# A change to a kernel

A Trainium2 kernel in Tile. Each change is traced through the code before it is run; then its result is given, and at the end why.

## The inputs

From the reference program:

~~~python
D_MODEL = 1024
BATCH = 1
SEQ = 512
DEPTH = 1
N_MIXERS = 4
QBLOCK = 128
NORM_EPS = 1e-6
NEG_BIG = -1e30
F32 = jnp.float32
DA_HEADS = 8
DA_HEAD_DIM = 64
DA_IN_WIDTH = 3 * DA_HEADS * 2 * DA_HEAD_DIM
NSA_HEADS = 16
NSA_KV_GROUPS = 2
NSA_HEAD_DIM = 64
NSA_QBLOCK = 64
CMP_BLOCK = 32
CMP_STRIDE = 16
CMP_HIDDEN = 256
SEL_BLOCK = 64
N_SELECT = 8
WINDOW = 512
NSA_IN_WIDTH = NSA_HEADS * NSA_HEAD_DIM + 6 * NSA_KV_GROUPS * NSA_HEAD_DIM + 3 * NSA_HEADS
GDN_HEADS = 8
GDN_HEAD_DIM = 128
GDN_CHUNK = 64
GDN_IN_WIDTH = 4 * GDN_HEADS * GDN_HEAD_DIM + 2 * GDN_HEADS
CONV_WIDTH = 4
LRU_WIDTH = D_MODEL
LRU_BLOCKS = 4
LRU_C = 8.0
N_GROUPS = 4
EXPERTS_PER_GROUP = 4
N_EXPERTS = N_GROUPS * EXPERTS_PER_GROUP
TOP_K_IN_GROUP = 2
D_EXPERT = 512
CTX_LEN = 256
GRID_W = 64
F_WIDTH = D_MODEL // 2
F_GROUPS = 4
F_GROUP_DIM = F_WIDTH // F_GROUPS
HEAD_DIM = 64
NA_WIDTH = D_MODEL - F_WIDTH
NA_HEADS = NA_WIDTH // HEAD_DIM
MIX_WIDTH = F_WIDTH + NA_WIDTH
WIN_ROWS_MAX = 8
def setup_inputs(seed=0):
    out = dict(first_inputs(seed))
    for name, value in second_inputs(seed + 1).items():
        if name != "x":
            out[name + "_2"] = value
    return out
def setup_inputs(seed=0):
    import zlib
    import numpy as np
    out = dict(_drawn_inputs(seed))
    spreads = {}
    factors = {'norm_ffn': 2.993,
     'da_q_norm': 4.668,
     'da_k_norm': 3.983,
     'da_lambda_q1': 2.874,
     'da_lambda_k2': 7.724,
     'da_subln': 3.412,
     'moe_b_group': 4.564,
     'moe_b_router': 8.0,
     'ctx_2': 2.855,
     'norm_g_2': 7.559,
     'b_ada_2': 3.702,
     'q_norm_g_2': 8.0,
     'k_norm_g_2': 8.0,
     'rel_bias_2': 40.174}
    for name, (base, spread) in spreads.items():
        noise = np.random.default_rng([zlib.crc32(name.encode()), seed]).standard_normal(out[name].shape)
        drawn = base * np.exp(spread * noise) if base else spread * noise
        out[name] = jnp.asarray(drawn.astype(out[name].dtype))
    for name, factor in factors.items():
        out[name] = (out[name] * factor).astype(out[name].dtype)
    return out
~~~

## The kernel

This version passes the check below. Parts that the changes do not touch are left out, as marked.

~~~python
import math
from contextlib import ExitStack
import numpy as np
import concourse.bass as bass
import concourse.tile as tile
from concourse import mybir
from concourse._compat import with_exitstack
F16 = mybir.dt.float16
F32 = mybir.dt.float32
I32 = mybir.dt.int32
AF = mybir.ActivationFunctionType
ALU = mybir.AluOpType
AX = mybir.AxisListType
PSUM = bass.MemoryType.PSUM
DRAM = bass.MemoryType.DRAM
P = 128
T = 512
D = 1024
NT = 4
KD = 8
EPS = 1e-6
NEG = -1e30
SW = 256.0
NE = 16
CAP = 96
NHALF = 257
def _table(items):
    t, n = {}, 0
    for name, w in items:
        t[name] = (n, n + w)
        n += w
    return t, n
COLS, NSMALL = _table((("qg", 1), ("kg", 1), ("subln", 1), ("q2g", 1), ("k2g", 1), ("g2", 8), ("cx", 8), ("cc", 8),
                       ("bada", 24), ("lam", 256), ("rb", 20), ("wr", 160), ("gffn", 8)))
CC, NCST = _table((("ident", 128), ("tri", 128), ("iota", CAP), ("tokid", 4), ("g16", NE), ("e96", NE), ("sel", 2),
                   ("hs", 8)))
MASTER0 = 256.0
def _consts():
    c = np.zeros((P, NCST), np.float32)
    def put(name, a):
        c[:, CC[name][0]:CC[name][1]] = np.broadcast_to(np.asarray(a, np.float32), (P, CC[name][1] - CC[name][0]))
    p = np.arange(P)[:, None]
    m = np.arange(512)[None, :] - 384 - p
    master = np.where(m > 0, NEG, MASTER0 * m).astype(np.float32)
    masks = np.zeros((P, 3, 256), np.float32)
    cc = np.arange(P) // 8
    kcw = np.arange(256) // 8
    for v, t in enumerate((0, 1, 3)):
        qc = 16 * t + cc[:, None]
        kc = 16 * t - 8 + kcw[None, :]
        cs = np.clip(qc - 8, 0, 48)
        ok = (kc >= cs) & (kc < cs + 16) & (kc >= 0) & (kc < 64)
        masks[:, v] = np.where(ok, 0.0, NEG)
    put("ident", np.eye(P))
    put("tri", p < np.arange(P)[None, :])
    put("iota", np.arange(CAP) - 4096)
    put("tokid", p + 128 * np.arange(4)[None, :])
    put("g16", np.arange(NE))
    put("e96", np.arange(NE) * CAP)
    put("sel", p % 32 == np.arange(2)[None, :])
    put("hs", 2.0 ** -np.arange(1, 9) / MASTER0)
    i = np.arange(256)
    half = (i % 4) * 64 + i // 4
    ls = np.append(half, 256)
    ang = 2 * np.pi * ((half[:, None] * ls[None, :]) % T) / T
    cs = np.concatenate([np.cos(ang), -np.sin(ang[:, :256])], 1)
    cs = cs.reshape(2, P, 513).transpose(1, 0, 2).reshape(P, 1026)
    nyq = np.cos(np.pi * ls)[None, :]
    d = np.arange(P)
    ang = 2 * np.pi * ((d[:, None] * d[None, :]) % P) / P
    cs128 = np.concatenate([np.cos(ang), np.sin(ang)], 1)
    f = np.float32
    return {"cst": c, "master": master, "mask": masks.reshape(P, 768), "dft": cs.astype(f), "nyq": nyq.astype(f),
            "dfg": cs128.astype(f)}
def _window(rel):
    q = np.arange(P)
    k = np.arange(256)
    dr = k[None, :] % 8 - q[:, None] % 8 + 7
    dc = np.clip(k[None, :] // 8 - 8 - q[:, None] // 8, -15, 15) + 15
    return rel[:, dr, dc].transpose(1, 0, 2).reshape(P, 8 * 256)
@with_exitstack
def block_kernel(ctx: ExitStack, tc: tile.TileContext, a, out, dbg=None):
    nc = tc.nc
    const = ctx.enter_context(tc.tile_pool(name="const", bufs=1))
    big = ctx.enter_context(tc.tile_pool(name="big", bufs=1))
    wk = ctx.enter_context(tc.tile_pool(name="wk", bufs=1))
    tiny = ctx.enter_context(tc.tile_pool(name="tiny", bufs=3))
    psm = ctx.enter_context(tc.tile_pool(name="psm", bufs=4, space=PSUM))
    pst = ctx.enter_context(tc.tile_pool(name="pst", bufs=2, space=PSUM))
    pss = ctx.enter_context(tc.tile_pool(name="pss", bufs=2, space=PSUM))
    dram = ctx.enter_context(tc.tile_pool(name="dram", bufs=1, space=DRAM))
    def bank(kind, name):
        return {"mm": psm, "tp": pst, "sc": pss}[kind].tile([P, 512], F32, tag=kind, name=name)
    def slot(name):
        return big.tile([P, 4096], F32, tag="slot", bufs=6, name=name)
    def xslot(name):
        return big.tile([P, 4096], F32, tag="x", name=name)
    def w4(name, dt=F32):
        t = wk.tile([P, D], F32, tag="w4", bufs=5, name=name)
        return t if dt == F32 else t.bitcast(dt)
    def w2(name):
        return wk.tile([P, 512], F32, tag="w2", bufs=5, name=name)
    def sqt(name):
        return wk.tile([P, 512], F32, tag="sq", bufs=2, name=name)
    def h15(name):
        return wk.tile([P, 768], F16, tag="h15", bufs=5, name=name)
    def mm(o, lhsT, rhs, start, stop):
        nc.tensor.matmul(o, lhsT=lhsT, rhs=rhs, start=start, stop=stop)
    def mm3(o, lh, ll, rh, rl, first, last):
        mm(o, lh, rh, first, False)
        mm(o, lh, rl, False, False)
        mm(o, ll, rh, False, last)
    def stt(o, in0, sc, in1, op0=ALU.mult, op1=ALU.add):
        return nc.vector.scalar_tensor_tensor(o, in0, sc, in1, op0=op0, op1=op1)
    def hilo(h, l, src, scale=1.0):
        nc.scalar.activation(h, src, AF.Copy, scale=scale)
        if isinstance(scale, float) and scale == 1.0:
            return nc.vector.tensor_tensor(l, src, h, op=ALU.subtract)
        return stt(l, src, scale, h, op1=ALU.subtract)
    x_in = xslot("x_in").rearrange("p (t d) -> p t d", t=NT)
    cst = const.tile([P, NCST], F32, name="cst")
    gmixB = w4("gmixB")
    sm = const.tile([P, NSMALL], F32, name="sm")
    nc.sync.dma_start(x_in[:, 0, :], a["x"][0:P, :])
    nc.sync.dma_start(gmixB, a["norm_mix"].partition_broadcast(P))
    nc.sync.dma_start(cst, a["cst"])
    for t in range(1, NT):
        nc.sync.dma_start(x_in[:, t, :], a["x"][t * P:(t + 1) * P, :])
    def S(name, i=0, n=1):
        lo = COLS[name][0]
        return sm[:, lo + i:lo + i + n]
    def K(name, i=0, n=None):
        lo, hi = CC[name]
        return cst[:, lo + i:(hi if n is None else lo + i + n)]
    ident = K("ident")
    mhalf = const.tile([P, 8], F32, name="mhalf")
    nc.gpsimd.memset(mhalf, -0.5)
    def load(src, name, width=4096, parts=1, q=None):
        t = slot(name)
        v = t[:, :width].rearrange("p (k n) -> p k n", k=src.shape[1])
        n = src.shape[1] // parts
        for i in range(parts):
            (q or nc.sync).dma_start(v[:, i * n:(i + 1) * n], src[:, i * n:(i + 1) * n])
        return t
    def cols(w, c):
        return w[:, c * 512:(c + 1) * 512].rearrange("(k p) n -> p k n", p=P)
    def rsqrt(ss, n, mult, eps, name):
        u = tiny.tile([P, n], F32, tag=f"rs{n}", name=name + "u")
        nc.vector.tensor_scalar(u, ss, mult, eps, op0=ALU.mult, op1=ALU.add)
        r = tiny.tile([P, n], F32, tag=f"rr{n}", name=name + "r")
        nc.gpsimd.tensor_tensor(r, u, mhalf[:, :n], op=ALU.pow)
        return r
    def row_rstd(src, name):
        ss = tiny.tile([P, 1], F32, tag="ss", name=name + "ss")
        junk = sqt(name + "j").bitcast(F16)
        nc.scalar.activation(junk, src, AF.Square, accum_out=ss)
        return rsqrt(ss, 1, 1.0 / D, EPS, name)
    def transpose_to(o, in_, n=P):
        nc.tensor.transpose(o, in_, ident[:n, :n])
    def flip_rows(src, h, l, t, nm, scale):
        for g in range(2):
            pt = bank("tp", f"{nm}{t}{g}")
            for k in range(4):
                transpose_to(pt[:, k * P:(k + 1) * P], src[:, (g * 4 + k) * P:(g * 4 + k + 1) * P])
            o = (slice(None), slice(g * 4, g * 4 + 4), slice(t * P, (t + 1) * P))
            hilo(h[o], l[o], pt.rearrange("p (k t) -> p k t", k=4), scale)
    class Fill:
        def __init__(self, gen, total):
            self.gen, self.total, self.done, self.live = gen, total, 0, True
        def step(self, n=1):
            for _ in range(n):
                if self.live:
                    try:
                        next(self.gen)
                        self.done += 1
                    except StopIteration:
                        self.live = False
        def upto(self, frac):
            while self.live and self.done < frac * self.total:
                self.step()
        def drain(self):
            while self.live:
                self.step()
    def run_all(*gens):
        for g in gens:
            for _ in g:
                pass
    class Weights:
        def __init__(self, src, name, scale=SW, parts=1, pieces=4, width=4096, dst=None, q=None):
            self.r = load(src, name, width, parts, q)
            self.s = dst
            self.name, self.scale, self.pieces, self.width, self.i = name, scale, pieces, width, 0
        def piece(self, n=1):
            for _ in range(n):
                if self.i == self.pieces:
                    return
                if self.s is None:
                    self.s = big.tile([P, 2, 4096], F16, tag="spl", bufs=2, name=self.name + "s")
                w = self.width // self.pieces
                c = slice(self.i * w, (self.i + 1) * w)
                hilo(self.s[:, 0, c], self.s[:, 1, c], self.r[:, c], self.scale)
                self.i += 1
        @property
        def w(self):
            self.piece(self.pieces)
            v = self.s.rearrange("p v (k n) -> p v k n", n=512)
            return v[:, 0], v[:, 1]
    DQ = 1.0 / (64.0 * SW)
    def heads_norm(ps, o, name, desc):
        sq = sqt(name + "sq")
        nc.scalar.activation(sq, ps, AF.Square)
        ss = tiny.tile([P, 8], F32, tag="ss8", name=name + "ss8")
        nc.vector.reduce_sum(ss, sq.rearrange("p (h d) -> p h d", d=64), axis=AX.X)
        r = rsqrt(ss, 8, 1.0 / 64, EPS / (desc * desc), name)
        nc.vector.tensor_tensor(o.rearrange("p (h d) -> p h d", d=64), ps.rearrange("p (h d) -> p h d", d=64),
                                r[:, :, None].to_broadcast([P, 8, 64]), op=ALU.mult)
    def pairs_T(nats, gain, th, tl, name):
        n = len(nats) * P
        for j in range(4):
            pt = bank("tp", f"{name}p{j}")
            for t, nat in enumerate(nats):
                transpose_to(pt[:, t * P:(t + 1) * P], nat[:, j * P:(j + 1) * P])
            hilo(th[:, j, :n], tl[:, j, :n], pt[:, :n], gain(j))
            yield
    def project(ah, al, t, w, name, kk=range(KD), every=KD):
        ps = bank("mm", name)
        s = slice(t * P, (t + 1) * P)
        for i, k in enumerate(kk):
            mm3(ps, ah[:, k, s], al[:, k, s], w[0][:, k, :], w[1][:, k, :], k == kk[0], k == kk[-1])
            if i % every == every - 1 and k != kk[-1]:
                yield
        return ps
    def proj_heads(ah, al, n, w, gain, th, tl, desc, nm, nxt, every, late):
        nats = []
        for t in range(n):
            if t % 2 == 0:
                pair = w4(f"{nm}nat{t}")
            nat = pair[:, (t % 2) * 512:(t % 2) * 512 + 512]
            ps = yield from project(ah, al, t, w.w, f"{nm}{t}", every=every)
            if t == 0 and late:
                yield from late.pop()
            heads_norm(ps, nat, f"{nm}{t}", desc)
            if nxt:
                nxt.piece(-(-4 // n))
            nats.append(nat)
            yield
        late.append(pairs_T(nats, gain, th, tl, nm))
    def proj_plain(ah, al, n, w, evac, nm, nxt, every, late):
        for t in range(n):
            ps = yield from project(ah, al, t, w.w, f"{nm}{t}", every=every)
            if t == 0 and late:
                yield from late.pop()
            evac(t, ps)
            if nxt:
                nxt.piece(-(-4 // n))
            yield
    hT = slot("hT").bitcast(F16).rearrange("p (v k t) -> p v k t", v=2, k=KD)
    hTh, hTl = hT[:, 0], hT[:, 1]
    W = {}
    W["q0"] = Weights(cols(a["da_w_in"], 0), "wq0", parts=4)
    nc.sync.dma_start(sm, a["small"])
    W["k0"] = Weights(cols(a["da_w_in"], 2), "wk0")
    for t in range(NT):
        r = row_rstd(x_in[:, t, :], f"n{t}")
        stt(x_in[:, t, :], x_in[:, t, :], r, gmixB, op1=ALU.mult)
        if t > 0:
            flip_rows(x_in[:, t - 1, :], hTh, hTl, t - 1, "hp", 64.0)
        if t == 2:
            W["q0"].piece(2)
    flip_rows(x_in[:, NT - 1, :], hTh, hTl, NT - 1, "hp", 64.0)
    W["q0"].piece(2)
    lp = const.tile([P, 2], F32, name="lp")
    lj = const.tile([P, 64], F32, name="lj")
    for i in range(2):
        nc.vector.tensor_tensor_reduce(out=lj, in0=S("lam", 128 * i, 64), in1=S("lam", 128 * i + 64, 64), scale=1.0,
                                       scalar=0.0, op0=ALU.mult, op1=ALU.add, accum_out=lp[:, i:i + 1])
    le = const.tile([P, 2], F32, name="le")
    nc.scalar.activation(le, lp, AF.Exp)
    lam = const.tile([P, 1], F32, name="lam")
    lt = const.tile([P, 1], F32, name="lt")
    nc.vector.tensor_sub(lt, le[:, 0:1], le[:, 1:2])
    nc.vector.tensor_scalar(lam, lt, 0.2, -1.0, op0=ALU.add, op1=ALU.mult)
    gq = const.tile([P, 8], F32, name="gq")
    gk = const.tile([P, 8], F32, name="gk")
    for h in range(8):
        up = -((2 - h) // 2)
        nc.vector.tensor_scalar_mul(gq[:, h:h + 1], S("qg"), 16.0 * 2.0 ** up)
        nc.vector.tensor_scalar_mul(gk[:, h:h + 1], S("kg"), 16.0 * 2.0 ** (h - 2 - up))
    g2 = const.tile([P, 2], F32, name="g2s")
    nc.vector.tensor_scalar_mul(g2, S("q2g", 0, 2), 16.0)
    wog = const.tile([P, 1], F32, name="wog")
    nc.vector.tensor_scalar_mul(wog, S("subln"), 0.8 * SW)
    tri = const.tile([P, P], F16, name="tri")
    nc.vector.tensor_copy(tri, K("tri"))
    ones = const.tile([P, P], F16, name="ones")
    nc.gpsimd.memset(ones, 1.0)
    tokid = const.tile([P, 4], F16, name="tokid")
    nc.vector.tensor_copy(tokid, K("tokid"))
    misc = const.tile([P, 1152], F32, tag="misc", name="misc_a")
    master = misc[:, :512]
    nc.gpsimd.dma_start(master, a["master"])
    wrg = const.tile([P, KD, 20], F32, name="wrg")
    nc.vector.tensor_tensor(wrg, S("wr", 0, 160).rearrange("p (k n) -> p k n", k=KD),
                            S("gffn", 0, 8)[:, :, None].to_broadcast([P, KD, 20]), op=ALU.mult)
    vx = xslot("v01").bitcast(F16).rearrange("p (f v t n) -> p f v t n", f=2, v=2, t=NT)
    QK = [None, None]
    def proj_qkv(hf, every, nxt):
        late = []
        qk = QK[hf]
        vh, vl = vx[:, hf, 0], vx[:, hf, 1]
        W[f"v{hf}"] = Weights(cols(a["da_w_in"], 4 + hf), f"wv{hf}")
        yield from proj_heads(hTh, hTl, NT, W[f"q{hf}"], lambda j: gq[:, hf * 4 + j:hf * 4 + j + 1], qk[:, 0], qk[:, 1], DQ,
                              f"q{hf}", W[f"k{hf}"], every, late)
        if hf == 0:
            W["q1"] = Weights(cols(a["da_w_in"], 1), "wq1")
        yield from proj_heads(hTh, hTl, NT, W[f"k{hf}"], lambda j: gk[:, hf * 4 + j:hf * 4 + j + 1], qk[:, 2], qk[:, 3], DQ,
                              f"k{hf}", W[f"v{hf}"], every, late)
        if hf == 0:
            W["k1"] = Weights(cols(a["da_w_in"], 3), "wk1")
        def evac(t, ps):
            hilo(vh[:, t, :], vl[:, t, :], ps, 1.0 / SW)
        yield from proj_plain(hTh, hTl, NT, W[f"v{hf}"], evac, f"v{hf}", nxt, every, late)
    def qkslot(hf):
        QK[hf] = slot(f"qk{hf}").bitcast(F16).rearrange("p (v j t) -> p v j t", v=4, j=4)
    def attention(hf, fill):
        qh, ql, kh, kl = (QK[hf][:, i] for i in range(4))
        vh, vl = vx[:, hf, 0], vx[:, hf, 1]
        steps = [(h, i) for h in range(4) for i in range(NT)]
        st = {}
        pos = {}
        sums_h = {}
        def scores(h, i):
            n = P * (i + 1)
            nm = f"{hf * 4 + h}{i}"
            pscs = [bank("sc", f"s{nm}{c}") for c in range(2)]
            for step in range(3):
                for c in range(2):
                    r = slice(c * 64, c * 64 + 64)
                    A = (qh, qh, ql)[step]
                    B = (kh, kl, kh)[step]
                    mm(pscs[c][:, :n], A[r, h, i * P:(i + 1) * P], B[r, h, :n], step == 0, step == 2)
            st[h, i] = pscs
        def soft1(h, i):
# ... lines 344 to 347 left out
            if i == 0:
                sums_h[h] = tiny.tile([P, 2, 4], F32, tag="sums", name="sums" + nm)
            sums = sums_h[h]
            pex = []
            for c, ps in enumerate(st[h, i]):
                z = w2(f"z{nm}{c}")
                mx = tiny.tile([P, 1], F32, tag="mx", name=f"mx{nm}{c}")
                nc.vector.tensor_tensor_reduce(out=z[:, :n], in0=ps[:, :n], in1=master[:, 384 - P * i:],
                                               scale=1.0, scalar=-3e38, op0=ALU.add, op1=ALU.max, accum_out=mx)
                nmx = tiny.tile([P, 1], F32, tag="nmx", name=f"nmx{nm}{c}")
# ... lines 358 to 361 left out
        def soft2(h, i):
            n = P * (i + 1)
            nm = f"{hf * 4 + h}{i}"
            pex, sums = st[h, i], sums_h[h]
            rho = tiny.tile([P, 1], F32, tag="rho", name="rho" + nm)
            nc.vector.reciprocal(rho, sums[:, 1, i:i + 1])
            nc.vector.tensor_scalar(rho, rho, sums[:, 0, i:i + 1], lam, op0=ALU.mult, op1=ALU.mult)
            stt(pex[0][:, :n], pex[1][:, :n], rho, pex[0][:, :n])
            st[h, i] = pex[0]
        def flip(h, i):
            n = P * (i + 1)
            nm = f"{hf * 4 + h}{i}"
            pd = st[h, i]
            pt = bank("tp", "pt" + nm)
            for b in range(i + 1):
                transpose_to(pt[:, b * P:(b + 1) * P], pd[:, b * P:(b + 1) * P])
            pth, ptl = h15("pth" + nm), h15("ptl" + nm)
            hilo(pth[:, :n], ptl[:, :n], pt[:, :n], 256.0)
            st[h, i] = (pth, ptl)
        def values(h, i):
            if i == 0:
                pos[h] = bank("mm", f"o{hf * 4 + h}")
            pth, ptl = st.pop((h, i))
            hs = slice(h * P, (h + 1) * P)
            for b in range(i + 1):
                bs = slice(b * P, (b + 1) * P)
                mm3(pos[h][:, i * P:(i + 1) * P], pth[:, bs], ptl[:, bs], vh[:, b, hs], vl[:, b, hs], b == 0, b == i)
        def norm_o(h):
# ... lines 390 to 393 left out
            ss = tiny.tile([P, 4], F32, tag="oss", name=f"oss{head}")
            nc.vector.reduce_sum(ss, sq.rearrange("p (h d) -> p h d", d=P), axis=AX.X)
            ep = tiny.tile([P, 4], F32, tag="oep", name=f"oep{head}")
# ... lines 397 to 401 left out
        def scale_o(h):
            head = hf * 4 + h
            po, r = pos[h]
            on = w2(f"on{head}")
            nc.vector.tensor_tensor(on.rearrange("p (h d) -> p h d", d=P), po.rearrange("p (h d) -> p h d", d=P),
                                    r[:, :, None].to_broadcast([P, 4, P]), op=ALU.mult)
            pos[h] = on
        def flip_o(h):
            head = hf * 4 + h
            on = pos.pop(h)
            pt = bank("tp", f"ot{head}")
            for i in range(NT):
                transpose_to(pt[:, i * P:(i + 1) * P], on[:, i * P:(i + 1) * P])
            hilo(oTh[:, head, :].rearrange("p (c r) -> p c r", r=8), oTl[:, head, :].rearrange("p (c r) -> p c r", r=8),
                 pt.rearrange("p (r c) -> p c r", r=8))
# ... lines 417 to 439 left out
    qkslot(1)
    oT = slot("oT").bitcast(F16).rearrange("p (v k t) -> p v k t", v=2, k=KD)
    oTh, oTl = oT[:, 0], oT[:, 1]
    W["q1"].piece(4)
    attention(0, Fill(proj_qkv(1, 2, None), 56))
    csil = const.tile([P, KD, 32], F32, name="csil")
# ... lines 446 to 448 left out
    mod = const.tile([P, 24, 2], F32, name="mod")
    aff = const.tile([P, 2, KD], F32, name="aff")
    def modulation(n):
        r = load(cols(a["w_ada"], n), f"ada{n}").rearrange("p (k n) -> p k n", k=KD)
        yield
        ps = bank("mm", f"adap{n}")
# ... lines 455 to 469 left out
    XP = slot("XP").rearrange("p (t d) -> p t d", t=NT)
    cnT = const.tile([P, 4096], F16, tag="late", name="cnT")
    cnh, cnl = (cnT[:, i * 2048:(i + 1) * 2048].rearrange("p (k t) -> p k t", k=KD) for i in range(2))
    def out_rows(t, c, half):
        ps = bank("sc" if half and c else "mm", f"y{half}{t}{c}")
        s = slice(t * P, (t + 1) * P)
        cs = slice(c * 512, (c + 1) * 512)
        wh, wl = (v.rearrange("p (k c) n -> p k c n", c=2) for v in ws[half].w)
        for k in range(4):
            mm3(ps, oTh[:, half * 4 + k, s], oTl[:, half * 4 + k, s], wh[:, k, c, :], wl[:, k, c, :], k == 0, k == 3)
            if half == 0 and k == 1:
                yield
        stt(XP[:, t, cs], ps, 1.0 / (64.0 * SW), XP[:, t, cs])
        yield
# ... lines 484 to 502 left out
    def spread(col, o, nm):
        for c in range(2):
            ps = bank("mm", f"{nm}{c}")
            for q in range(4):
                mm(ps[:, q * P:(q + 1) * P], col(c * 4 + q).to_broadcast([P, P]), ident, True, True)
            nc.scalar.activation(o[:, c * 512:(c + 1) * 512], ps, AF.Copy)
            yield
    def wout(i):
        return Weights(a["da_w_out"][i * 512:(i + 1) * 512].rearrange("(k p) n -> p k n", p=P), f"wo{i}", wog)
    EW = []
    def eload():
        n = len(EW)
        if n < 3 * NE:
            e, j = divmod(n, 3)
            nm = ("w_gate", "w_up", "w_down")[j]
            EW.append(Weights(a[nm][e].rearrange("(k p) n -> p k n", p=P), f"{nm}{e}", dst=sdown if j == 2 else None))
    def behind():
        ada = {n: modulation(n) for n in range(6)}
# ... lines 521 to 543 left out
    attention(1, Fill(behind(), 44))
    sdown = xslot("sdown").bitcast(F16).rearrange("p (v n) -> p v n", v=2)
    gainB = w4("gainB")
    nc.gpsimd.dma_start(gainB, a["norm_ffn"].partition_broadcast(P))
    xs_d = dram.tile([T, D], F32, name="xs_d")
    y_d = dram.tile([NE * CAP, D], F32, name="y_d")
# ... lines 550 to 552 left out
    def row_norm(t):
        rs[t] = row_rstd(XP[:, t, :], f"m{t}")
    def scaled_rows(t):
        xs = w4(f"xs{t}")
        stt(xs, XP[:, t, :], rs[t], gainB, op1=ALU.mult)
        nc.gpsimd.dma_start(xs_d[t * P:(t + 1) * P, :], xs)
    def flip_x(t, g):
        if g == 0:
            xTs[t] = w4(f"xT{t}").rearrange("p (k t) -> p k t", k=KD)
        pt = bank("tp", f"xTp{t}{g}")
        for k in range(4):
            transpose_to(pt[:, k * P:(k + 1) * P], XP[:, t, (g * 4 + k) * P:(g * 4 + k + 1) * P])
        o, i = xTs[t][:, g * 4:g * 4 + 4, :], pt.rearrange("p (k t) -> p k t", k=4)
        if g == 0:
            nc.scalar.activation(o, i, AF.Copy)
        else:
            nc.vector.tensor_copy(o, i)
    def logits(t):
        for k in range(KD):
            mm(lgp[:, t * 20:(t + 1) * 20], xTs[t][:, k, :], wrg[:, k, :], k == 0, k == KD - 1)
# ... lines 573 to 594 left out
    mk = const.tile([P, 1152], F32, tag="misc", name="misc_m")
    off = [0]
    def t3(shape, dt=F32):
        n = int(np.prod(shape))
        v = mk[:, off[0]:off[0] + n]
        off[0] += n
        if dt != F32:
            v = v.bitcast(dt)[:, :n]
        if len(shape) > 1:
            names = "abcd"[:len(shape)]
            v = v.rearrange(f"p ({' '.join(names)}) -> p {' '.join(names)}", **{c: s for c, s in zip(names, shape)})
        return v
# ... lines 607 to 609 left out
    def biased(t):
        stt(lg[:, t, :], lgp[:, t * 20:(t + 1) * 20], rs[t], S("rb", 0, 20))
# ... lines 612 to 625 left out
    def first_max(v, n, oh):
        m = t3([4])
        nc.vector.reduce_max(m, v, axis=AX.X)
        nc.vector.tensor_tensor(oh, v, m[:, :, None].to_broadcast([P, 4, n]), op=ALU.is_ge)
        stt(oh, oh, -64.0, K("g16", 0, n)[:, None, :].to_broadcast([P, 4, n]))
        i = t3([4])
        nc.vector.tensor_reduce(i, oh, axis=AX.X, op=ALU.min)
        nc.vector.tensor_tensor(oh, oh, i[:, :, None].to_broadcast([P, 4, n]), op=ALU.is_equal)
        return m, oh
# ... lines 635 to 640 left out
    OH = t3([2, 4, NE])
# ... lines 642 to 644 left out
    m2, o2 = first_max(les2, NE, OH[:, 1])
    A16 = t3([4, NE], F16)
    nc.vector.tensor_tensor(A16, o1, o2, op=ALU.add)
    pk = bank("sc", "pk")
# ... lines 649 to 660 left out
    def slots_of(e):
        se = h15(f"se{e}")[:, :4 * CAP].rearrange("p (t c) -> p t c", t=4)
        nc.vector.tensor_tensor(se, rkm[:, :, e:e + 1].to_broadcast([P, 4, CAP]),
                                K("iota")[:, None, :].to_broadcast([P, 4, CAP]), op=ALU.is_equal)
        pi = bank("tp", f"pi{e}")
        for t in range(NT):
            mm(pi[:CAP, :1], se[:, t, :], tokid[:, t:t + 1], t == 0, t == NT - 1)
        return nc.vector.tensor_copy(ix[:CAP, e:e + 1], pi[:CAP, :1])
    DG = 1.0 / (64.0 * SW)
    HS = 16.0
    W4 = 4 * CAP
    xgs, ht, psg = {}, {}, {}
    def gather(e):
        xg = w4(f"xg{e}")
        nc.gpsimd.indirect_dma_start(out=xg[:CAP, :], out_offset=None, in_=xs_d[:, :],
                                     in_offset=bass.IndirectOffsetOnAxis(ap=ix[:CAP, e:e + 1], axis=0))
        xgs[e] = xg
    def flip_tokens(e):
        xg = xgs[e]
        h, l = h15(f"xgh{e}"), h15(f"xgl{e}")
        for g in range(2):
            pt = bank("tp", f"xgp{e}{g}")
            for k in range(4):
                transpose_to(pt[:, k * CAP:(k + 1) * CAP], xg[:CAP, (g * 4 + k) * P:(g * 4 + k + 1) * P], CAP)
            last = hilo(h[:, g * W4:(g + 1) * W4], l[:, g * W4:(g + 1) * W4], pt[:, :W4], 64.0)
        xgs[e] = [v.rearrange("p (k t) -> p k t", k=KD) for v in (h, l)]
        return last
# ... lines 688 to 701 left out
    def silu(e):
        sg = w2(f"sg{e}")
        nc.scalar.activation(sg[:, :W4], psg[e, 0][:, :W4], AF.Silu, scale=DG)
        ht[e] = sg
    def gated(e):
        sg = ht[e]
        stt(sg[:, :W4], psg[e, 1][:, :W4], DG * HS, sg[:, :W4], op1=ALU.mult)
        hx = h15(f"hx{e}")
        hilo(hx[:, :W4], hx[:, W4:], sg[:, :W4])
        ht[e] = hx
# ... lines 712 to 768 left out
    for e in range(NE):
# ... lines 770 to 778 left out
        else:
            W["k"] = Weights(cols(a["w_in"], 3), "bk")
            W["v"] = Weights(cols(a["w_in"], 4), "bv")
        nxt = EW[3 * e + 3] if e + 1 < NE else None
        if e > 0:
# ... lines 784 to 792 left out
    with tc.If(most > CAP):
# ... lines 794 to 798 left out
        y2_d = dram.tile([CAP, D], F32, name="y2_d")
        rr, rw, ri, xix = t3([4]), t3([4]), t3([4], I32), t3([1], I32)
        with tc.For_i(1, (T + CAP - 1) // CAP, 1):
            nc.vector.tensor_scalar(rj, rj, -float(CAP), None, op0=ALU.add)
            with tc.For_i(0, NE, 1) as e:
# ... lines 804 to 820 left out
                for j, nm in enumerate(("w_gate", "w_up")):
                    r = slot("x" + nm).rearrange("p (k n) -> p k n", k=KD)
                    nc.sync.dma_start(r, a[nm][bass.ds(e, 1)].rearrange("o (k p) n -> p (o k) n", p=P))
                    ps = bank("mm", f"xgu{j}")
# ... lines 825 to 830 left out
                nc.vector.tensor_tensor(sg[:, :W4], pgu[1][:, :W4], sg[:, :W4], op=ALU.mult)
                r = slot("xw_down").rearrange("p (k n) -> p k n", k=4)
                nc.sync.dma_start(r, a["w_down"][bass.ds(e, 1)].rearrange("o (k p) n -> p (o k) n", p=P))
                y = w4("xy")
# ... lines 835 to 850 left out
                for v in (rj, w16):
                    nc.vector.tensor_copy(tmp, v)
                    nc.vector.tensor_copy(v[:, :, :NE - 1], tmp[:, :, 1:])
                    nc.vector.tensor_copy(v[:, :, NE - 1:], tmp[:, :, :1])
    yg = [slot(f"yg{i}").rearrange("p (t d) -> p t d", t=NT) for i in range(2)]
    def fetch(t):
        for j in range(2):
            nc.gpsimd.indirect_dma_start(out=yg[j][:, t, :], out_offset=None, in_=y_d[:, :],
                                         in_offset=bass.IndirectOffsetOnAxis(ap=posi[:, j, t:t + 1], axis=0))
    def combined(t):
        for j in range(2):
            stt(XP[:, t, :], yg[j][:, t, :], wmain[:, j, t:t + 1], XP[:, t, :])
    if dbg == "x2":
# ... lines 864 to 869 left out
        return
    kvc = slot("kvc")
    kvc16 = kvc[:, :2048].bitcast(F16)
    kch, kcl = (kvc16[:, i * 1024:(i + 1) * 1024].rearrange("p (j t) -> p j t", j=4) for i in range(2))
    vch, vcl = (kvc16[:, 2048 + i * 1024:2048 + (i + 1) * 1024].rearrange("p (t n) -> p t n", t=2) for i in range(2))
    AB = [w4(f"AB{i}") for i in range(2)]
    xnT = slot("xnT").bitcast(F16).rearrange("p (v k t) -> p v k t", v=2, k=KD)
    xh, xl = xnT[:, 0], xnT[:, 1]
    xr = {}
    rr = {}
    def row_scale(t):
        rr[t] = row_rstd(XP[:, t, :], f"xn{t}")
    def row_affine(t):
        x = w4(f"xr{t}")
        stt(x, XP[:, t, :], rr[t], AB[0], op1=ALU.mult)
        nc.gpsimd.tensor_tensor(x, x, AB[1], op=ALU.add)
        xr[t] = x
    def row_flip(t):
        flip_rows(xr[t], xh, xl, t, "xnp", 16.0)
    def evac_vc(t, ps):
        hilo(vch[:, t, :], vcl[:, t, :], ps, 1.0 / SW)
    late = []
    cps = {}
    def project_c(nm, t):
        ps = bank("mm", f"{nm}{t}")
        w = W[nm[0]].w
        s = slice(t * P, (t + 1) * P)
        for k in range(KD):
            mm3(ps, cnh[:, k, s], cnl[:, k, s], w[0][:, k, :], w[1][:, k, :], k == 0, k == KD - 1)
        cps[nm, t] = ps
    def load_bias(j):
        nb = lc[:, 1024:1536]
        nc.gpsimd.dma_start(nb, a["nbias"][:, j * 512:(j + 1) * 512])
        nc.gpsimd.tensor_scalar(nb, nb, 2048.0, None, op0=ALU.mult)
    late = []
    with tc.manual_schedule():
        gated(NE - 1)
        W["k"].piece(1)
        down(NE - 1, W["k"])
        W["k"].piece(1)
        for t in range(NT):
            fetch(t)
        W["v"].piece(2)
        run_all(spread(lambda k: aff[:, 0, k:k + 1], AB[0], "aB"))
        W["v"].piece(1)
        run_all(spread(lambda k: mod[:, k, 0:1], AB[1], "bB"))
        W["v"].piece(1)
        project_c("kc", 0)
        project_c("kc", 1)
        project_c("vc", 0)
        combined(0)
        row_scale(0)
        combined(1)
        row_affine(0)
        row_scale(1)
        combined(2)
        row_affine(1)
        row_flip(0)
        row_scale(2)
        evac_vc(0, cps["vc", 0])
        project_c("vc", 1)
        combined(3)
        row_scale(3)
        W["q"] = Weights(cols(a["w_in"], 2), "bq", q=nc.scalar)
        row_affine(2)
        row_flip(1)
        evac_vc(1, cps["vc", 1])
        row_affine(3)
        cnat = w4("kcnat")
        heads_norm(cps["kc", 0], cnat[:, :512], "kc0", D2)
        row_flip(2)
        heads_norm(cps["kc", 1], cnat[:, 512:], "kc1", D2)
        row_flip(3)
        maskb = const.tile([P, 1152], F32, tag="misc", name="misc_b")
        mask = maskb[:, :768]
        nc.sync.dma_start(mask, a["mask"])
        lc = const.tile([P, 2048], F32, tag="late", name="late_b")
        nbm = [lc[:, i * 512:(i + 1) * 512] for i in range(2)]
        for t in nbm:
            nc.gpsimd.memset(t[:, 256:], 0.0)
        load_bias(0)
    late.append(pairs_T([cnat[:, :512], cnat[:, 512:]], lambda j: g2[:, 1:2], kch, kcl, "kc"))
    qkx = slot("qkx").bitcast(F16).rearrange("p (v j t) -> p v j t", v=4, j=4)
    qxh, qxl, kxh, kxl = (qkx[:, i] for i in range(4))
    run_all(proj_heads(xh, xl, NT, W["k"], lambda j: g2[:, 1:2], kxh, kxl, D2, "kx", None, KD, late))
    W["ng"] = Weights(cols(a["w_in"], 5), "ngw")
    ngv = slot("ngv")
    ng = ngv[:, :2048].rearrange("p (t n) -> p t n", t=NT)
    vx16 = ngv[:, 2048:].bitcast(F16).rearrange("p (v t n) -> p v t n", v=2, t=NT)
    vxh, vxl = vx16[:, 0], vx16[:, 1]
    VT = [[(0, 448, 64), (64, 0, 64)]] + [[(0, 64 + 128 * i, 128)] for i in range(3)]
    for b in range(4):
        ps = bank("mm", f"vx{b}")
        vw = W["v"].w
        for k in range(KD):
            for o, s0, n in VT[b]:
                s = slice(s0, s0 + n)
                mm3(ps[o:o + n, :], xh[:, k, s], xl[:, k, s], vw[0][:, k, :], vw[1][:, k, :], k == 0, k == KD - 1)
        if b == 0:
            run_all(late.pop())
        hilo(vxh[:, b, :], vxl[:, b, :], ps, 1.0 / SW)
        W["q"].piece()
    W["f"] = Weights(cols(a["w_in"], 0), "bf")
    run_all(proj_heads(xh, xl, NT, W["q"], lambda j: g2[:, 0:1], qxh, qxl, D2, "qx", W["ng"], KD, late))
    for t in range(NT):
        s = slice(t * P, (t + 1) * P)
        ps = bank("mm", f"ng{t}")
        gw = W["ng"].w
        for k in range(KD):
            mm3(ps, xh[:, k, s], xl[:, k, s], gw[0][:, k, :], gw[1][:, k, :], k == 0, k == KD - 1)
        if t == 0:
            run_all(late.pop())
        W["f"].piece()
        nc.scalar.activation(ng[:, t, :], ps, AF.Silu, scale=D2)
    cT = xslot("cT").bitcast(F16).rearrange("p (v k t) -> p v k t", v=2, k=KD)
    cTh, cTl = cT[:, 0], cT[:, 1]
    dfg = lc[:, 1536:1792].bitcast(F16).rearrange("p (v n) -> p v n", v=2)
    yT = kvc[:, 2048:].bitcast(F16).rearrange("p (v g t) -> p v g t", v=2, g=4)
    SC = 1.0 / 65536.0
    def fourier():
        dft = w2("dft")[:, :256]
        nc.gpsimd.dma_start(dft, a["dfg"])
        hilo(dfg[:, 0], dfg[:, 1], dft, 1024.0)
        abh, abl = (w4(f"ab{i}", F16).rearrange("p (s g c) -> p s g c", s=2, g=4) for i in range(2))
        cr = load(a["dft"].rearrange("p (s n) -> p s n", s=2), "dftr", 1026)
        fw = W["f"].w
        fold, nyps = {}, {}
        nyh, nyl = lc[0:1, 1792:].bitcast(F16), maskb[0:1, 768:1024].bitcast(F16)
        def first(g):
            fh, fl = fold[g]
            ps = bank("mm", f"ab{g}")
            for s in range(2):
                for q in range(2):
                    cs = slice(q * 256 + s * P, q * 256 + (s + 1) * P)
                    ds_ = slice(q * P, (q + 1) * P)
                    mm3(ps[:, s * 256 + q * P:s * 256 + (q + 1) * P], fh[:, cs], fl[:, cs], dfg[:, 0, ds_], dfg[:, 1, ds_],
                        True, True)
            nyp = bank("tp", f"nyp{g}")
            mm3(nyp[0:1, :P], fh[:, 512:513], fl[:, 512:513], dfg[:, 0, :P], dfg[:, 1, :P], True, True)
            yield
            hilo(abh[:, :, g, :], abl[:, :, g, :], ps.rearrange("p (s c) -> p s c", s=2), 1.0 / 4096.0)
            hilo(nyh[:, g * P:(g + 1) * P], nyl[:, g * P:(g + 1) * P], nyp[0:1, :P], 1.0 / 4096.0)
            yield
        for g in range(4):
            ps = bank("mm", f"u{g}")
            gs = slice(g * P, (g + 1) * P)
            for k in range(KD):
                mm3(ps, fw[0][:, k, gs], fw[1][:, k, gs], xh[:, k, :], xl[:, k, :], k == 0, k == KD - 1)
                if k % 2:
                    yield
            ut = w4(f"u{g}")
            u = ut[:, :512]
            nc.scalar.activation(u, ps, AF.Copy, scale=1.0 / SW)
            if g > 0:
                yield from first(g - 1)
            uv = u.rearrange("p (c r) -> p c r", r=8)
            f = w4(f"f{g}")
            for s, op in enumerate((ALU.add, ALU.subtract)):
                fv = f[:, s * 256:(s + 1) * 256].rearrange("p (c r) -> p c r", r=4)
                nc.vector.tensor_tensor(fv[:, 1:], uv[:, 1:, 0:4], uv[:, 63:0:-1, 7:3:-1], op=op)
                nc.vector.tensor_tensor(fv[:, 0, 1:4], uv[:, 0, 1:4], uv[:, 0, 7:4:-1], op=op)
            nc.vector.tensor_copy(f[:, 0:1], u[:, 0:1])
            nc.vector.memset(f[:, 256:257], 0.0)
            nc.vector.tensor_copy(f[:, 512:513], u[:, 4:5])
            fold[g] = h15(f"fh{g}")[:, :513], h15(f"fl{g}")[:, :513]
            hilo(*fold[g], f[:, :513])
            yield
        W["fg"] = Weights(cols(a["w_in"], 1), "fgw")
        yield from first(3)
        cw = big.tile([P, 2, 4096], F16, tag="spl", bufs=2, name="dfts")
        hilo(cw[:, 0, :1026], cw[:, 1, :1026], cr[:, :1026], 1024.0)
        cwh, cwl = (cw[:, i, :1026].rearrange("p (s n) -> p s n", s=2) for i in range(2))
        nyq = w2("nyq")[0:1, :257]
        nc.gpsimd.dma_start(nyq, a["nyq"])
        nys = const.tile([1, 257], F16, name="nys")
        nc.vector.tensor_scalar(nys, nyq, 1024.0, None, op0=ALU.mult)
        for g in range(4):
            pp_, pq = bank("mm", f"yp{g}"), bank("mm", f"yq{g}")
            for s in range(2):
                mm3(pp_[:, :257], abh[:, s, g, :P], abl[:, s, g, :P], cwh[:, s, :257], cwl[:, s, :257], s == 0, False)
                mm3(pq[:, :256], abh[:, s, g, P:], abl[:, s, g, P:], cwh[:, s, 257:], cwl[:, s, 257:], s == 0, s == 1)
            gs = slice(g * P, (g + 1) * P)
            mm(pp_[:, :257], nyh[:, gs], nys, False, False)
            mm(pp_[:, :257], nyl[:, gs], nys, False, True)
            yield
            t = w4(f"yt{g}")
            q, yv = t[:, :256], t[:, 512:]
            nc.scalar.activation(q, pq[:, :256], AF.Copy, scale=SC)
            qv = q.rearrange("p (c r) -> p c r", r=4)
            pv = pp_[:, :256].rearrange("p (c r) -> p c r", r=4)
            y8 = yv.rearrange("p (c r) -> p c r", r=8)
            stt(y8[:, :, 0:4], pv, SC, qv)
            stt(y8[:, 63:0:-1, 7:3:-1], pv[:, 1:], SC, qv[:, 1:], op1=ALU.subtract)
            stt(y8[:, 0, 7:4:-1], pv[:, 0, 1:4], SC, qv[:, 0, 1:4], op1=ALU.subtract)
            nc.vector.tensor_scalar(yv[:, 4:5], pp_[:, 256:257], SC, None, op0=ALU.mult)
            hilo(yT[:, 0, g, :], yT[:, 1, g, :], yv)
            W["fg"].piece()
            yield
        f4 = Weights(a["w_four"].rearrange("(k p) n -> p k n", p=P), "wfour", width=2048)
        W["o0"] = Weights(cols(a["w_out"], 0), "bo0")
        fos = {}
        def fouriered(t):
            s = slice(t * P, (t + 1) * P)
            ps = bank("mm", f"fo{t}")
            for g in range(4):
                mm3(ps, yT[:, 0, g, s], yT[:, 1, g, s], f4.w[0][:, g, :], f4.w[1][:, g, :], g == 0, g == 3)
            yield
            fg = fos[t]
            stt(fg[:, 512:], ps, D2, fg[:, :512], op1=ALU.mult)
            yield
            pt = bank("tp", f"fT{t}")
            for k in range(4):
                transpose_to(pt[:, k * P:(k + 1) * P], fg[:, 512 + k * P:512 + (k + 1) * P])
            hilo(cTh[:, 0:4, s], cTl[:, 0:4, s], pt.rearrange("p (k t) -> p k t", k=4), 4.0)
        for t in range(NT):
            ps = yield from project(xh, xl, t, W["fg"].w, f"fg{t}", every=2)
            fos[t] = w4(f"fg{t}")
            nc.scalar.activation(fos[t][:, :512], ps, AF.Silu, scale=D2)
            f4.piece()
            yield
            if t > 0:
                yield from fouriered(t - 1)
        W["o0"].piece(2)
        yield from fouriered(3)
        W["o0"].piece(2)
    ISC = 1.0 / 2048.0
    KEYS = [[(0, 448, 64), (64, 0, 192)], [(0, 64, 256)], [(0, 192, 256)], [(0, 320, 192), (192, 0, 64)]]
    VB = [[0, 1], [1, 2], [2, 3], [3, 0]]
    def neighbours(fill):
        steps = [(j, t) for j in range(4) for t in range(NT)]
        st, pos = {}, {}
        def scores(j, t):
            pscs = [bank("sc", f"ns{t}{j}{c}") for c in range(2)]
            for (o, s0, n), (bh, bl) in [(x, (kxh, kxl)) for x in KEYS[t]] + [((256, 0, 256), (kch, kcl))]:
                for step in range(3):
                    for c in range(2):
                        r = slice(c * 64, c * 64 + 64)
                        A = (qxh, qxh, qxl)[step]
                        B = (bh, bl, bh)[step]
                        mm(pscs[c][:, o:o + n], A[r, j, t * P:(t + 1) * P], B[r, j, s0:s0 + n], step == 0, step == 2)
            st[j, t] = pscs
        def soft(j, t):
            if t == 0:
                if j > 0:
                    load_bias(j)
                pos[j, "b"] = lc[:, 1024:1536]
                pos[j, "s"] = tiny.tile([P, 8], F32, tag="nsum", name=f"nsum{j}")
            sums = pos[j, "s"]
            zs = []
            for c in range(2):
                nm = f"n{j}{t}{c}"
                m = nbm[c]
                if t != 2:
                    v = (0, 1, 1, 2)[t] * 256
                    nc.gpsimd.tensor_tensor(m[:, :256], pos[j, "b"][:, c * 256:(c + 1) * 256], mask[:, v:v + 256], op=ALU.add)
                z = w2("z" + nm)
                mx = tiny.tile([P, 1], F32, tag="mx", name="mx" + nm)
                nc.vector.tensor_tensor_reduce(out=z, in0=st[j, t][c], in1=m, scale=1.0, scalar=-3e38, op0=ALU.add,
                                               op1=ALU.max, accum_out=mx)
                nmx = tiny.tile([P, 1], F32, tag="nmx", name="nmx" + nm)
                nc.vector.tensor_scalar(nmx, mx, -ISC, None, op0=ALU.mult)
                nc.scalar.activation(z, z, AF.Exp, bias=nmx, scale=ISC, accum_out=sums[:, 2 * t + c:2 * t + c + 1])
                zs.append(z)
            st[j, t] = zs
        def flip(j, t):
            ps = []
            for c in range(2):
                z = st[j, t][c]
                nm = f"n{j}{t}{c}"
                pt = bank("tp", "pt" + nm)
                for b in range(4):
                    transpose_to(pt[:, b * P:(b + 1) * P], z[:, b * P:(b + 1) * P])
                pth, ptl = h15("pth" + nm), h15("ptl" + nm)
                hilo(pth[:, :512], ptl[:, :512], pt, 256.0)
                ps.append((pth, ptl))
            st[j, t] = ps
        def values(j, t):
            if t == 0:
                pos[j] = bank("mm", f"na{j}")
            for c in range(2):
                pth, ptl = st[j, t][c]
                hs = slice((2 * j + c) * 64, (2 * j + c + 1) * 64)
                os_ = slice((2 * t + c) * 64, (2 * t + c + 1) * 64)
                for b in range(4):
                    bs = slice(b * P, (b + 1) * P)
                    vh, vl, vb = (vxh, vxl, VB[t][b]) if b < 2 else (vch, vcl, b - 2)
                    mm3(pos[j][:, os_], pth[:, bs], ptl[:, bs], vh[:, vb, hs], vl[:, vb, hs], b == 0, b == 3)
        def gated_o(j):
            rc = tiny.tile([P, 8], F32, tag="nrc", name=f"nrc{j}")
            nc.vector.reciprocal(rc, pos[j, "s"])
            nc.vector.tensor_scalar(rc, rc, 1.0 / 4096.0, None, op0=ALU.mult)
            on = sqt(f"non{j}")
            nc.vector.tensor_tensor(on.rearrange("p (h d) -> p h d", d=64), pos[j].rearrange("p (h d) -> p h d", d=64),
                                    rc[:, :, None].to_broadcast([P, 8, 64]), op=ALU.mult)
            nc.vector.tensor_tensor(on.rearrange("p (t d) -> p t d", t=4), on.rearrange("p (t d) -> p t d", t=4),
                                    ng[:, :, j * P:(j + 1) * P], op=ALU.mult)
            pos[j] = on
        def flip_o(j):
            pt = bank("tp", f"nT{j}")
            for t in range(NT):
                transpose_to(pt[:, t * P:(t + 1) * P], pos[j][:, t * P:(t + 1) * P])
            hilo(cTh[:, 4 + j, :], cTl[:, 4 + j, :], pt, 4.0)
        n = len(steps)
        for s in range(n + 4):
            if s < n:
                scores(*steps[s])
            fill.upto((s + 0.4) / (n + 1))
            if s < n:
                soft(*steps[s])
            if 1 <= s <= n:
                flip(*steps[s - 1])
            if s >= 2 and (s - 2) % 4 == 3 and s - 2 < n:
                gated_o(steps[s - 2][0])
            fill.upto((s + 0.8) / (n + 1))
            if 1 <= s <= n:
                values(*steps[s - 1])
            if s >= 3 and (s - 3) % 4 == 3 and s - 3 < n:
                flip_o(steps[s - 3][0])
        fill.drain()
    neighbours(Fill(fourier(), 72))
    gB = w4("gB")
    gxc = const.tile([P, KD], F32, name="gxc")
    nc.vector.tensor_scalar(gxc, mod[:, 16:24, 0], 1.0 / (4.0 * SW), None, op0=ALU.mult)
    run_all(spread(lambda k: gxc[:, k:k + 1], gB, "gB"))
    W["o1"] = Weights(cols(a["w_out"], 1), "bo1")
    ow = [W["o0"].w, W["o1"].w]
    op = out.rearrange("(r c) d -> c r d", r=8)
    for t in range(NT):
        for c in range(2):
            ps = bank("mm", f"z{t}{c}")
            for k in range(KD):
                s = slice(t * P, (t + 1) * P)
                mm3(ps, cTh[:, k, s], cTl[:, k, s], ow[c][0][:, k, :], ow[c][1][:, k, :], k == 0, k == KD - 1)
            cs = slice(c * 512, (c + 1) * 512)
            o = w2(f"out{t}{c}")
            nc.vector.tensor_tensor(o, ps, gB[:, cs], op=ALU.mult)
            nc.vector.tensor_tensor(XP[:, t, cs], XP[:, t, cs], o, op=ALU.add)
        nc.sync.dma_start(op[16 * t:16 * t + 16], XP[:, t, :])
def host_arrays(i):
    f = lambda n: np.asarray(i[n])
    rep = lambda v: np.broadcast_to(np.asarray(v).reshape(1, -1), (P, np.size(v)))
    colT = lambda v: np.asarray(v).reshape(-1, P).T
    parts = {
        "qg": np.tile(f("da_q_norm")[0], 2)[:, None],
        "kg": np.tile(f("da_k_norm")[0], 2)[:, None],
        "subln": f("da_subln")[0][:, None],
        "q2g": np.tile(f("q_norm_g_2")[0], 2)[:, None],
        "k2g": np.tile(f("k_norm_g_2")[0], 2)[:, None],
        "g2": colT(f("norm_g_2")[0]),
        "cx": colT(f("c_2")[0]),
        "cc": colT(f("c_ctx_2")),
        "bada": colT(f("b_ada_2")[0]),
# ... lines 1222 to 1226 left out
    return {
        "x": f("x")[0], "small": np.concatenate([parts[n] for n in COLS], 1), **_consts(),
        "da_w_in": f("da_w_in")[0], "da_w_out": f("da_w_out")[0], "norm_mix": f("norm_mix")[0], "norm_ffn": f("norm_ffn")[0],
        "w_gate": f("moe_w_gate")[0], "w_up": f("moe_w_up")[0], "w_down": f("moe_w_down")[0],
        "w_ada": f("w_ada_2")[0], "w_in": f("w_in_2")[0], "w_four": f("w_four_2")[0], "w_out": f("w_out_2")[0],
        "ctx": f("ctx_2")[0], "nbias": _window(f("rel_bias_2")[0]),
    }
def kernel(**inputs):
# ... lines 1235 to 1239 left out
    for n, v in arrays.items():
        aps[n[3:]] = nc.dram_tensor(n, v.shape, mybir.dt.from_np(v.dtype), kind="ExternalInput").ap()
    out = nc.dram_tensor("out", (T, D), F32, kind="ExternalOutput").ap()
# ... lines 1243 to 1247 left out
~~~

## The check

Each version is built for the chip and then run in the instruction-level simulator with its race detector on. The run must end, and the outputs must be finite and agree with the reference within bounds. A version can fail by a data race, a semaphore race, a deadlock, NaN or inf, wrong values, a read of memory that it has not written, or a refusal by the build. The simulator fills memory that was never written with NaN and refuses most reads of bytes that still belong to an earlier tile. Tile gives a tile its slot at its first write; tiles of one tag take their slots in the order in which the code first writes them, while other ready work may be reordered; a deadlock over slots is found when the kernel is built.

## Change 1, to the kernel above

~~~diff
--- before.py
+++ after.py
@@ -92,9 +92,9 @@
     def bank(kind, name):
         return {"mm": psm, "tp": pst, "sc": pss}[kind].tile([P, 512], F32, tag=kind, name=name)
     def slot(name):
-        return big.tile([P, 4096], F32, tag="slot", bufs=6, name=name)
+        return big.tile([P, 4096], F32, tag="slot", bufs=9, name=name)
     def xslot(name):
-        return big.tile([P, 4096], F32, tag="x", name=name)
+        return slot(name)
     def w4(name, dt=F32):
         t = wk.tile([P, D], F32, tag="w4", bufs=5, name=name)
         return t if dt == F32 else t.bitcast(dt)
@@ -195,7 +195,7 @@
                 if self.i == self.pieces:
                     return
                 if self.s is None:
-                    self.s = big.tile([P, 2, 4096], F16, tag="spl", bufs=2, name=self.name + "s")
+                    self.s = slot(self.name + "s").bitcast(F16).rearrange("p (v n) -> p v n", v=2)
                 w = self.width // self.pieces
                 c = slice(self.i * w, (self.i + 1) * w)
                 hilo(self.s[:, 0, c], self.s[:, 1, c], self.r[:, c], self.scale)
@@ -1036,7 +1036,7 @@
             yield
         W["fg"] = Weights(cols(a["w_in"], 1), "fgw")
         yield from first(3)
-        cw = big.tile([P, 2, 4096], F16, tag="spl", bufs=2, name="dfts")
+        cw = slot("dfts").bitcast(F16).rearrange("p (v n) -> p v n", v=2)
         hilo(cw[:, 0, :1026], cw[:, 1, :1026], cr[:, :1026], 1024.0)
         cwh, cwl = (cw[:, i, :1026].rearrange("p (s n) -> p s n", s=2) for i in range(2))
         nyq = w2("nyq")[0:1, :257]
~~~

### Trace

1. The hunks, in order.
- `slot`: tag `"slot"` in pool `big` goes from `bufs=6` to `bufs=9`, shape `[P, 4096]` F32.
- `xslot`: `x_in`, `v01`, `sdown`, `cT` leave tag `"x"` (pool default, 1 slot) for tag `"slot"`.
- `Weights.piece`: split weights leave tag `"spl"` (2 slots, `[P, 2, 4096]` F16) for a bitcast `slot` tile.
- `cw` ("dfts"): the same move. No PSUM bank, semaphore or instruction changes.

2. Space. Each tile is 4096 × 4 = 16384 bytes per partition; a `spl` tile is 2 × 4096 × 2 = 16384. Before: 6 + 1 + 2 = 9 slots, 147456 bytes. After: 9 × 16384 = 147456. The printed lines keep no other use of `"x"` or `"spl"`. A leftover `tag="spl"` in an unprinted part would add slots; `down`, `hidden`, `behind` and `context_rows` are left out and are not guessed at.

3. Shape of the new views. `[P, 4096]` F32 bitcast to F16 is `[P, 8192]`; `"p (v n) -> p v n", v=2` gives `[P, 2, 4096]`. `self.s[:, 0, c]` covers bytes 0 to 8191 and `self.s[:, 1, c]` bytes 8192 to 16383, the old layout. `self.s.rearrange("p v (k n) -> p v k n", n=512)` yields k = 8. Splitting a dim of a view needs no contiguity. All operands remain F16 in SBUF, legal for ScalarE and VectorE writes and TensorE reads.

4. Is any read now ahead of its write? The property `w` calls `self.piece(self.pieces)` before returning views, so every piece is written under `self.s`. For `f4`, `width=2048`, pieces of 512 write columns 0..2047 of both halves; `fouriered` reads `g` in 0..3, columns 0..2047. For `cw`, `hilo(cw[:, 0, :1026], cw[:, 1, :1026], ...)` writes exactly what `cwh`, `cwl` read. No byte of an earlier tenant is read.

5. Does a formerly aliased tile depend on the previous tenant's bytes? `vx` halves are written by `evac` for t = 0..3 before `values`. `cT` rows 0:4 come from `fouriered`, rows 4..7 from `flip_o`. `sdown` is written through `dst=sdown` by `piece`. Each is written under its own name.

6. Can the slots run out? At any point of program order the old code held at most 6 + 1 + 2 tiles, so the live count in program order stays at most 9. The new risk is different: early DMA loads may take slots formerly kept for `spl` and `x`. First writes within a tag follow code order, so a tile is allocated only after all earlier-written ones, and those live at that point number at most 8. Execution in code order is always feasible, provided the old code never wrote a tile ahead of a release that came later in code order.

7. Start, by hand. First writes: `x_in`(1), `wq0`(2), `wk0`(3), `hT`(4), `wq0s`(5), `wv0`(6), `wk0s`(7), `qk0`(8). `wq0` is released after its fourth piece, `x_in` after the last `flip_rows`. Then `wq1`, `wv0s`, `wk1`, `v01`: live are `hT`, `qk0`, `wv0s`, `wq1`, `wk1`, `v01`, at most `wk0s`, `wv0`: 8. It fits.

8. Late peak, inside `fourier`. Long-lived: `XP`, `kvc`, `xnT`, `qkx`, `ngv` = 5. `dftr` makes 6, `bfs` 7. `W["fg"] = Weights(...)` loads `fgw` while `dftr` is unread. In the old code that is a seventh tile of the 6-slot tag: `fgw` waited until `hilo(cw...)` released `dftr`. So the proviso of step 6 is broken here and needs a count.

9. That count in the new order. At the `fgw` write: 5 + `dftr` + `bfs` (last read by the g = 3 matmuls, earlier in code) + `fgw` = 8. `cT`: `flip_o` first runs at s = 6; `fill.upto` has then reached about 6.8/17 × 72 ≈ 29 steps, and `fgw` comes after 4 × 5 + 3 × 2 = 26 steps, so `cT` and `dfts` arrive close by. With `bfs` released: 5 + `dftr`, `fgw`, `dfts`, `cT` = 9. It fits exactly; `dftr` then leaves, `fgws` takes its place: 9.

10. Next peak. `wfour` and `bo0` load together. `dfts` was last read at g = 3 and `fgw` at its fourth piece, both earlier. Live: 5 + `cT`, `fgws`, `wfour`, `bo0` = 9. Then `f4.piece()` first writes `wfours`: the tenth. Which slot frees? `wfour` needs `wfours`; `fgws` is read until t = 3. The old code let `bo0` wait, as a seventh `slot` tile; now `bo0` is written first and holds the slot until `W["o0"].piece`, which needs `bo0s`.

11. Can another tile leave? `fgws` frees after `project` t = 1..3, which do not read `wfours`; but `f4.w` matmuls of `fouriered(0)` sit before t = 2 in code, and `qkx` frees only after `scores` at s = 15 (fill reaches this near step 45, s ≈ 10). Ready work may be reordered, so `fg2`, `fg3` and later `scores` can pass the blocked work if banks allow. `"mm"` has 4 banks, `fo` tiles unwritten while blocked, yet `fo0` precedes `fg2` in first-write order of tag `"mm"`, blocking `fg2`. `scores` use `"sc"`, freed by `soft`, needing `w2` freed by `flip`, which needs `"tp"`: `fT0` precedes later `pt` tiles and waits on `fo0`. The bank of `na3` is likewise behind `fo0`. `w2` has 5 slots, so `qkx` is not released.

12. Forecast. Space, shapes and reads hold. The cycle `wfours` → free slot → `fgws`/`qkx` → `fo0`/`fT0` → `wfours` holds on every schedule, and the build should find this slot deadlock.

Verdict before the run: it deadlocks (chance of passing: 10 in 100).

### Result

The version deadlocked.

~~~text
DeadlockException: Deadlock detected!
Tile wfours_10049 (needed by I-10050, InstActivation from kernel.py::116) is waiting for a slot of tag 'slot' of pool 'big' (bufs=9); all of that tag's slots are held by XP_1893, bo0_9982, cT_9005, fgws_9788, kvc_8041, ngv_8545, qkx_8384, wfour_9980, xnT_8044.
Tile zn301_10406 (needed by I-10408, InstCustomDveAnt from kernel.py::1127) is waiting for a slot of tag 'w2' of pool 'wk' (bufs=5); all of that tag's slots are held by zn220_10175, zn221_10181, zn230_10284, zn231_10291, zn300_10399.
Tile ns131_10467 (needed by I-10469, InstMatmult from kernel.py::108) is waiting for a slot of tag 'sc' of pool 'pss' (bufs=2); all of that tag's slots are held by ns031_10348, ns130_10466.
If the tiles on a line above must be live at the same time, raise bufs= for their tag or give some of them another tag.
  line 1243, in kernel: with tile.TileContext(nc) as tc:
~~~

## Trying a fix

Step 10 found this fault: the nine `slot` holders in the message are its five long-lived tiles plus `cT`, `fgws`, `wfour` and `bo0`, so `wfours` has no slot. The `w2` and `sc` lines are the backlog of step 11. `bo0` is loaded too early.

~~~diff
--- before.py
+++ after.py
@@ -1067,5 +1067,4 @@
             yield
         f4 = Weights(a["w_four"].rearrange("(k p) n -> p k n", p=P), "wfour", width=2048)
-        W["o0"] = Weights(cols(a["w_out"], 0), "bo0")
         fos = {}
         def fouriered(t):
@@ -1090,4 +1089,5 @@
             if t > 0:
                 yield from fouriered(t - 1)
+        W["o0"] = Weights(cols(a["w_out"], 0), "bo0")
         W["o0"].piece(2)
         yield from fouriered(3)
~~~

`wfours` now becomes the ninth tile, not the tenth. After the loop, `fgws`, `wfour` and `xnT` have had their last reads earlier in code, so `bo0` and `bo0s` bring the count from six to at most eight, `wfours` included. Later, `bo1` and `bo1s` meet only `XP`, `cT` and `bo0s`, once `bo0` is split. Space and generator steps are unchanged. The remaining risk is a fault that the deadlock hid from the simulator. Chance of passing: 88 in 100.

The patched version passed the check.

The run confirms that the build orders this version and that its outputs pass; the patched version was not run on a chip. The patch cures the deadlock and keeps the merged tag. It moves the load of `bo0` behind the `fg` projections in code; the load may still be issued earlier than that place, but its slot now comes after that of `wfours`. By the same count, splitting all of `wfour` before the loop and then loading `bo0` would also leave nine tiles, but no run tested that.

## Why change 1 failed

The deciding rule is the check's: tiles of one tag are first written in code order. So a prefetch that stands ahead of a split tile in code takes a slot ahead of it. Before the change `"spl"` protected these lines: `wfours` drew from its own tag, and `bo0`, a seventh `slot` tile, waited until the split released `wfour`.

On a chip. The build stops while the instructions are being ordered, so no program exists and nothing reaches a chip.

The trace in hindsight. Step 10 decided it, with nine holders and a tenth tile; the patched version, which changes only the place of the `bo0` load, passed. Step 11's `w2` and `"sc"` chain agrees with the message; its `fT0` link follows from the code and is not named there.

Step 6 is false in "the live count in program order stays at most 9" and "number at most 8": at `wfours` nine are live and it is the tenth. Steps 8 and 10 corrected this.

Step 3 is false in "All operands remain F16": the source `self.r` of each split is F32. The new views are F16, and the layout holds.

Step 7 is false in its order: `proj_qkv` loads `wq1` before the second `proj_heads` runs the `pairs_T` that first writes `qk0`. The slots there still suffice.

Step 9's "26 steps" holds: each g yields 4 + 1 and each `first` 2, and the `fgw` load runs after all 26 yields, in step 27.

Step 2 rested on left-out lines holding no `"spl"` tile; no space refusal was reported.

To carry over. When several pool tags are merged into one tag with the summed `bufs`, recount the live tiles at each first write in code order. Look hardest where a prefetch load used to wait for a slot while a split tile drew from its own tag.
